# A change to a kernel

A Trainium2 kernel in raw Bass. Each change is traced through the code before it is run; then its result is given, and at the end why.

## The inputs

From the reference program:

~~~python
D_MODEL = 1024
BATCH = 1
SEQ = 512
DEPTH = 1
HEAD_DIM = 64
A_HEADS = 6
A_BRANCHES = ((128, 1), (512, 4), (2048, 16))
B_HEADS = 4
B_KEY_DIM = 32
B_VAL_DIM = 64
B_GATE_RANK = 16
B_GATE_TAU = 16.0
B_CHUNK = 16
C_HEADS = 6
C_BLOCK = 256
C_TOPK = 3
C_QCHUNK = 16
REL_BUCKETS = 32
REL_MAX_DIST = 2048
D_FF = 4 * D_MODEL
EPS = 1e-6
NEG_INF = -1e30
A_WIDTH = A_HEADS * HEAD_DIM
B_QK = B_HEADS * B_KEY_DIM
B_WIDTH = B_HEADS * B_VAL_DIM
C_WIDTH = C_HEADS * HEAD_DIM
MIX_WIDTH = A_WIDTH + B_WIDTH + C_WIDTH
IN_SIZES = (A_WIDTH, A_WIDTH, A_WIDTH, B_QK, B_QK, B_WIDTH, B_WIDTH, B_GATE_RANK, C_WIDTH, C_WIDTH, C_WIDTH)
IN_WIDTH = sum(IN_SIZES)
D_RNN = 1280
RNN_BLOCK = 64
N_RNN_BLOCKS = D_RNN // RNN_BLOCK
CONV_WIDTH = 4
LRU_C = 8.0
N_HEADS_MLA = 16
QK_NOPE = 64
QK_ROPE = 32
V_HEAD = 64
Q_LORA = 384
KV_LORA = 256
ROPE_THETA = 10000.0
Q_BLOCK = 128
D_FF_2 = 2816
FFN_CONV = 3
D_IN = D_RNN + Q_LORA + KV_LORA + QK_ROPE + 2 * D_MODEL
def setup_inputs(seed=0):
    out = dict(first_inputs(seed))
    for name, value in second_inputs(seed + 1).items():
        if name != "x":
            out[name + "_2"] = value
    return out
def setup_inputs(seed=0):
    import zlib
    import numpy as np
    out = dict(_drawn_inputs(seed))
    spreads = {}
    factors = {'norm1_w': 3.622,
     'gla_b_a': 4.137,
     'gla_norm_w': 8.0,
     'norm2_w': 3.366,
     'final_norm_w': 2.829,
     'b_ada_2': 3.409,
     'norm1_g_2': 8.0,
     'conv_b_2': 7.486,
     'b_gate_a_2': 64.0,
     'b_gate_x_2': 64.0,
     'q_norm_g_2': 8.0,
     'w_uq_2': 3.319,
     'kv_norm_g_2': 8.0,
     'norm2_g_2': 8.0,
     'ffn_conv_b_2': 33.593,
     'final_g_2': 7.708}
    for name, (base, spread) in spreads.items():
        noise = np.random.default_rng([zlib.crc32(name.encode()), seed]).standard_normal(out[name].shape)
        drawn = base * np.exp(spread * noise) if base else spread * noise
        out[name] = __import__('jax').numpy.asarray(drawn.astype(out[name].dtype))
    for name, factor in factors.items():
        out[name] = (out[name] * factor).astype(out[name].dtype)
    return out
~~~

## The kernel

This version passes the check below. Parts that the changes do not touch are left out, as marked.

~~~python
import math
from contextlib import ExitStack
import numpy as np
import concourse.bass as bass
from concourse import mybir
F32 = mybir.dt.float32
F32R = mybir.dt.float32r
I32 = mybir.dt.int32
ACT = mybir.ActivationFunctionType
ALU = mybir.AluOpType
AX_X = mybir.AxisListType.X
ds = bass.ds
P = 128
SEQ = 512
D_MODEL = 1024
KT = D_MODEL // P
# ... lines 17 to 23 left out
B_HEADS, B_KEY, B_VAL, B_RANK, B_TAU = 4, 32, 64, 16, 16.0
REL_BUCKETS, REL_MAX_DIST = 32, 2048
A_W, C_W, B_QK, B_W = A_HEADS * HEAD_DIM, C_HEADS * HEAD_DIM, B_HEADS * B_KEY, B_HEADS * B_VAL
COL_AQ, COL_AK, COL_AV = 0, A_W, 2 * A_W
COL_B = 3 * A_W
COL_CQ = COL_B + 2 * B_QK + 2 * B_W + B_RANK
COL_CK, COL_CV = COL_CQ + C_W, COL_CQ + 2 * C_W
NB_B = 7
PAIRS = (A_HEADS + C_HEADS) // 2
TAB = SEQ + P
GLA_GROUP = 4
GLA_GROUPS = B_VAL // GLA_GROUP
FF_GROUPS = 4 * D_MODEL // D_MODEL
# ... lines 37 to 39 left out
RT = D_RNN // P
LOG_TERMS = tuple(range(17, 0, -2))
N_MLA, NOPE, ROPE, VH, Q_LORA, KV_LORA = 16, 64, 32, 64, 384, 256
QKD = NOPE + ROPE
QT, KVT = Q_LORA // P, KV_LORA // P
ROPE_THETA = 10000.0
D_FF2, FFN_CONV = 2816, 3
FT = D_FF2 // P
COL_LAT, COL_ROPE, COL_GATE = D_RNN, D_RNN + Q_LORA + KV_LORA, D_RNN + Q_LORA + KV_LORA + ROPE
DOWN_KS = (8, 7, 7)
RNN_KS = (5, 5)
VEC_GROUPS = [
    [("norm1_w", 8), ("norm2_w", 8), ("final_norm_w", 8), ("gla_norm_w", 2), ("gla_b_a", 1), ("norm1_g_2", 8),
     ("q_norm_g_2", 3), ("kv_norm_g_2", 2), ("norm2_g_2", 8), ("final_g_2", 8), ("c_2", 8),
     ("conv_b_2", 10), ("b_gate_a_2", 10), ("b_gate_x_2", 10), ("lru_param_2", 10)],
    [("conv_w_2", 40), ("b_ada_2", 48)],
    [("ffn_conv_w0", 44), ("ffn_conv_w1", 44)],
    [("ffn_conv_w2", 44), ("ffn_conv_b_2", 44)],
]
VEC = {}
VEC_ROWS = []
_at = 0
for _g in VEC_GROUPS:
    VEC_ROWS.append((_at, sum(n for _, n in _g)))
    for _name, _n in _g:
        VEC[_name] = _at
        _at += _n
N_VEC = _at
C_IDENT, C_STRIP = 0, P
# ... lines 69 to 85 left out
    scale = math.sqrt(HEAD_DIM)
# ... lines 87 to 102 left out
def repeat(eng, n, body):
    if n == 1:
        body(0)
    elif n > 1:
        with eng.Fori(0, n) as i:
            body(i)
def peeled(eng, n, body):
    body(0)
    repeat(eng, n - 1, lambda i: body(i + 1))
class Steps:
    def __init__(self, eng, sem):
        self.eng, self.sem, self.before, self.k, self.at, self.inside = eng, sem, 0, 0, 0, False
# ... lines 115 to 117 left out
        self.k, self.at, self.per, self.inside = 0, per * i, per, True
    def leave(self, rounds):
        assert self.k == self.per, (self.k, self.per)
        self.before, self.k, self.at, self.inside = self.before + self.per * rounds, 0, 0, False
# ... lines 122 to 127 left out
    blocks = 0
    def __init__(self, nb, ks=(KT,), counted=True):
        assert counted or nb % 2 == 0
        self.n0, self.b0, self.nb, self.ks = Phase.slots, Phase.blocks, nb, ks
        Phase.slots += nb * len(ks)
        Phase.blocks += nb * counted
    def slot(self, n):
        return (self.n0 + n) % 2
    def bank(self, b):
        return (self.b0 + b) % 2
def hybrid_stack(nc, io, out):
    Phase.slots = Phase.blocks = 0
    ctx = ExitStack()
    with ctx:
        sems = {}
        def S(name):
            if name not in sems:
                sems[name] = ctx.enter_context(nc.semaphore(name))
            return sems[name]
# ... lines 147 to 155 left out
        xT = keep("xT", [P, KT, SEQ])
        actH = keep("actH", [P, KT, SEQ], F32R)
        actL = keep("actL", [P, KT, SEQ], F32R)
        Wraw = [keep(f"Wraw{i}", [P, KT, P]) for i in range(2)]
        WH = [keep(f"WH{i}", [P, KT, P], F32R) for i in range(2)]
        WL = [keep(f"WL{i}", [P, KT, P], F32R) for i in range(2)]
        const = keep("const", [P, N_CONST])
        ones = keep("ones", [P, P])
        vec = keep("vec", [P, N_VEC])
        cact = keep("cact", [P, KT])
        mod = keep("mod", [P, 6 * KT])
# ... lines 167 to 170 left out
        T = [keep(f"T{i}", [P, SEQ]) for i in range(6)]
        R = top[0]
        END = nc.sbuf_usable_end
        ident = const[:, C_IDENT:C_IDENT + P]
# ... lines 175 to 194 left out
        xn, vrows, onehot, maskt, relb, tabs, wa2 = region([
            ("xn", [P, TB, D_MODEL], F32), ("vrows", [P, len(VEC_GROUPS), P], F32), ("onehot", [REL_BUCKETS, TAB], F32),
            ("maskt", [2 * PAIRS, TAB], F32), ("relb", [REL_BUCKETS, 2 * PAIRS], F32), ("tabs", [2 * PAIRS, TAB], F32),
            ("wa2", [B_RANK, B_QK], F32)], R + size(bT.shape))
# ... lines 199 to 213 left out
        yout, yrow = region([("yout", [P, KT, SEQ], F32), ("yrow", [P, TB, D_MODEL], F32)])
        ps = ctx.enter_context(nc.psum_tensor("ps", [P, 8, SEQ], F32))
        tab_dram = nc.dram_tensor("tab_dram", [2 * PAIRS, TAB], F32, kind="Internal").ap()
        strip_dram = nc.dram_tensor("strip_dram", [2 * PAIRS, P, SEQ], F32, kind="Internal").ap()
        bv_dram = nc.dram_tensor("bv_dram", [B_W, SEQ], F32, kind="Internal").ap()
        gB = Phase(NB_B)
        gQK = Phase(4 * PAIRS // 2)
        gV = Phase(PAIRS)
        gOut = Phase(KT)
        gFF = [(Phase(KT, counted=False), Phase(KT, counted=False)) for _ in range(FF_GROUPS)]
        gX = Phase(RT)
# ... lines 225 to 229 left out
        gPM = Phase(KT)
        gOut2 = Phase(KT)
        gUp = Phase(2 * FT, counted=False)
        gDown = Phase(KT, DOWN_KS)
        s_raw = [S("raw0_loaded"), S("raw1_loaded")]
        s_hi, s_lo = S("weights_high"), S("weights_low")
        s_mm = S("block_multiplied")
        s_ev = S("block_evacuated")
        def wcols(name, rows0, kts):
            return io[name][rows0:rows0 + kts * P, :].rearrange("(k p) c -> p k c", p=P)
# ... lines 240 to 242 left out
        for ph, dmas in ([(gB, 1), (gQK, 1), (gV, 1), (gOut, 3)] + [(g, 1) for pair in gFF for g in pair]
                         + [(gX, 1), (gGate, 1), (gLat, 1), (gRope, 3), (gPR, 1), (gHead, 4), (gPM, 1), (gOut2, 1),
                            (gUp, 1), (gDown, 1)]):
# ... lines 246 to 249 left out
        def landed(ph, j, i=0, per=2):
# ... lines 251 to 263 stand in the diff
        def _(sp):
            def load(n, slot, pieces):
                if not isinstance(n, int) or n >= 2:
                    sp.wait_ge(s_lo, n - 1)
                for dst, src in pieces:
                    sp.dma_start(dst, src).then_inc(s_raw[slot], 16)
            def stream(ph, per, rounds, piece, first=0):
                def body(i):
# ... lines 272 to 282 stand in the diff
                    if name.startswith("ffn_conv_w"):
                        src = io["ffn_conv_w_2"][int(name[-1])]
                    elif name == "conv_w_2":
                        src = io[name].rearrange("k c -> (k c)")
                    else:
                        src = io[name]
                    sp.dma_start(vrows[r:r + n, g, :], src.rearrange("(r c) -> r c", c=P)).then_inc(S("vec_loaded"), 16)
                    r += n
# ... lines 291 to 299 stand in the diff
                slot = gQK.slot(j)
                load(gQK.n0 + c, slot, [(Wraw[slot][:], w_in[:, :, ds(P * i + bases[j], P)])])
# ... lines 302 to 439 left out
            for k in DOWN_KS:
                downs.append(wcols("w_down_2", r * P, k))
# ... lines 442 to 450 stand in the diff
                pool.wait_ge(s_hi, n + 1)
                nc.gpsimd.tensor_tensor(WL[slot][:, 0:kts, :], Wraw[slot][:, 0:kts, :],
                                        WH[slot][:, 0:kts, :].bitcast(F32), ALU.subtract).then_inc(s_lo, 1)
            def lows(ph, per, rounds, first=0, extra=0):
                def body(i):
                    for j in range(per):
                        low((per + extra) * i + (ph.n0 + first + j), ph.slot(first + j), ph.ks[(first + j) % len(ph.ks)])
# ... lines 458 to 508 left out
                        def body(p, ph=ph):
                            for j in range(2):
                                low(2 * FF_SLOTS * o + 2 * p + (ph.n0 + j), ph.slot(j))
# ... lines 512 to 532 left out
        def _(act):
            own = Steps(act, S("scalar_steps"))
            A = nc.scalar.activation
            def high(ph, j, n, loaded, kts=KT):
                act.wait_ge(*loaded)
                if not isinstance(n, int) or n >= 2:
                    act.wait_ge(s_mm, n - 1)
                slot = ph.slot(j)
                A(WH[slot][:, 0:kts, :], Wraw[slot][:, 0:kts, :], ACT.Copy).then_inc(s_hi, 1)
            def highs(ph, per, rounds, first=0):
                def body(i):
                    for j in range(per):
                        high(ph, first + j, per * i + (ph.n0 + first + j), landed(ph, first + j, i, per),
                             ph.ks[(first + j) % len(ph.ks)])
                repeat(act, rounds, body)
            def ff_high(ph, j, o, p, at=0):
# ... lines 549 to 566 stand in the diff
                for k in range(tiles):
# ... lines 568 to 583 stand in the diff
            act.wait_ge(s_ev, gB.b0 + NB_B)
            A(bT[:, 4:6, :], bT[:, 4:6, :], ACT.Silu).then_inc(S("gla_silu"), 1)
# ... lines 586 to 651 left out
            def pair(p):
                a_step(2 * p + 2, 0)
                a_step(2 * p + 3, 1)
                pair_high("a", p, actH)
            repeat(act, PAIRS - 1, pair)
# ... lines 657 to 667 stand in the diff
            def relu(ph, o, gi, p, j):
                b = 2 * FF_SLOTS * o + 2 * p + (ph.b0 + j)
                f = 2 * KT * o + 2 * p + (KT * gi + j)
                act.wait_ge(s_mm, 2 * FF_SLOTS * o + 2 * p + (ph.n0 + j + 1))
# ... lines 672 to 680 left out
            def ff_group(o):
                for gi in range(2):
                    one, two = gFF[gi]
                    nxt = gFF[gi + 1][0] if gi == 0 else None
                    def first(p, one=one, gi=gi):
                        for j in range(2):
                            ff_high(one, j, o, p + 1)
                            relu(one, o, gi, p, j)
                        for j in range(2):
                            square_high(o, gi, p, j)
                    (repeat if o or gi else peeled)(act, KT // 2 - 1, first)
                    for j in range(2):
                        ff_high(two, j, o, 0)
# ... lines 694 to 715 stand in the diff
            norm_highs("n4", KT, lambda k: actH[:, k, :], lambda k: mod[:, k:k + 1])
# ... lines 717 to 739 left out
                def body(i):
                    for j in range(2):
                        if ahead:
                            high(gGate, 2 + j, 2 * i + (gGate.n0 + 2 + j), landed(gGate, 2 + j, i))
                        else:
                            high(gLat, j, gLat.n0 + j, landed(gLat, j))
                        act.wait_ge(s_mm, 2 * i + (gGate.n0 + j + 1))
                        A(dst[:, ds(2 * i + (j - t0), 1), :].rearrange("p a t -> p (a t)"), ps[:, gGate.bank(j), :],
                          ACT.Sigmoid).then_inc(S("gate_evacuated"), 1)
                        if rnn:
                            rnn_sigmoids(2 * i, j)
                    if rnn:
                        rnn_rest(2 * i)
# ... lines 753 to 827 left out
            def pm_round(p):
                for j in range(2):
                    sem, v = landed(gPM, 2 + j)
# ... lines 831 to 833 left out
            repeat(act, KT // 2 - 1, pm_round)
# ... lines 835 to 846 stand in the diff
                    act.wait_ge(S("up_low"), t - 1)
                A(act2[:, j, :], cg[:, j, :], ACT.Silu).then_inc(S("up_silu"), 1)
# ... lines 849 to 851 left out
            def up_round(p):
                for j in range(2):
                    for h in range(2):
                        sem, v = landed(gUp, 2 * j + 2 + h)
                        high(gUp, h, 4 * p + (gUp.n0 + 2 * j + 2 + h), (sem, 32 * p + v))
                    up_parts(2 * p + j, j)
                    up_high(2 * p + j, j)
# ... lines 859 to 863 left out
            for h in range(2):
                high(gDown, h, gDown.n0 + h, landed(gDown, h), DOWN_KS[h])
# ... lines 866 to 878 stand in the diff
            V = nc.vector
            def vcol(name, k=0):
                return vec[:, VEC[name] + k:VEC[name] + k + 1]
            def copies(ph, per, rounds, dst, first=0, after=0):
                def body(i):
                    for j in range(per):
                        n = per * i + (ph.n0 + first + j)
# ... lines 886 to 897 stand in the diff
                                       ).then_inc(S("norm_scaled"), 1)
            def norm_split(name, tiles, src, gain, dstL, dstH, shift=None, by=None):
# ... lines 900 to 909 left out
            def norm_parts(name, *args, **kw):
                dve.wait_ge(*N(name, "root", 1))
                own.done(V.reciprocal(rstd[:], rstd[:]))
                norm_split(name, *args, **kw)
            def low(name, k, dstL, dstH, shift):
                dve.wait_ge(*N(name, "high", k + 1))
                t = T[2 + k % 4][:]
                if shift is None:
                    V.tensor_tensor(dstL(k), t, dstH(k).bitcast(F32), ALU.subtract).then_inc(S("norm_low"), 1)
# ... lines 919 to 930 stand in the diff
                q = slice(h * TAB // 2, (h + 1) * TAB // 2)
                V.scalar_tensor_tensor(tabs[:, q], ps[0:2 * PAIRS, 3 + h, 0:TAB // 2], math.sqrt(HEAD_DIM), maskt[:, q],
                                       ALU.mult, ALU.add).then_inc(S("tabs_ready"), 1)
# ... lines 934 to 1031 left out
            def pair(p):
                own.enter(p, 2 * TB)
                a_head(2 * p + 2, 0, p + 1)
                a_head(2 * p + 3, 1, p + 1)
                pair_low("a", p, actL, actH)
# ... lines 1037 to 1043 stand in the diff
            dve.wait_ge(S("c_ready"), 1)
            sp0, sp1, sp2 = nsp[:, 0, :], nsp[:, 1, :], nsp[:, 2, :]
# ... lines 1046 to 1070 left out
            def by_two(body):
                return lambda q: (body(2 * q, 0), body(2 * q + 1, 1))
            def ff_group(o):
                for gi in range(2):
                    one, two = gFF[gi]
                    def first(p, h, one=one, gi=gi):
                        for j in range(2):
                            f = 2 * KT * o + 2 * p + (KT * gi + j)
                            dve.wait_ge(S("hid_relu"), f + 1)
                            if not isinstance(f, int) or f >= 2:
                                dve.wait_ge(S("hid_low"), f - 1)
                            V.tensor_tensor(T[2 + j][:], T[j][:], T[j][:], ALU.mult).then_inc(S("hid_squared"), 1)
                        for j in range(2):
                            f = 2 * KT * o + 2 * p + (KT * gi + j)
                            dve.wait_ge(S("hid_high"), f + 1)
                            u = lambda t: t[:, ds(2 * p + (KT * gi + j), 1), :].rearrange("p a t -> p (a t)")
                            V.tensor_tensor(u(UL), T[2 + j][:], u(UH).bitcast(F32), ALU.subtract).then_inc(S("hid_low"), 1)
# ... lines 1088 to 1108 stand in the diff
                                     ALU.add))
            own.done(V.scalar_tensor_tensor(gainA[:, 0, :], mod[:, KT:2 * KT], 1.0,
                                            vec[:, VEC["norm1_g_2"]:VEC["norm1_g_2"] + KT], ALU.add, ALU.mult))
            V.tensor_tensor(gainA[:, 0, :], gainA[:, 0, :], vec[:, VEC["final_norm_w"]:VEC["final_norm_w"] + KT], ALU.mult
                            ).then_inc(S("mod_ready"), 1)
# ... lines 1114 to 1233 left out
                V.tensor_tensor(Qp[:, par, :], ps[:, 0, :], CS[:], ALU.mult).then_inc(S("m_q_ready"), 1)
# ... lines 1235 to 1250 left out
            def pm_round(i):
                for j in range(2):
# ... lines 1253 to 1258 left out
                    V.tensor_tensor(T[j][:], T[j][:], m(gR), ALU.add).then_inc(S("merged"), 1)
                for j in range(2):
                    m = lambda t: t[:, ds(2 * i + j, 1), :].rearrange("p a t -> p (a t)")
# ... lines 1262 to 1276 stand in the diff
            def ffn_conv(t, j, h, dst, sem):
                dve.wait_ge(s_mm, 2 * t + (gUp.n0 + h + 1))
# ... lines 1279 to 1294 left out
            def up_round(p):
                own.enter(p, 8)
                up_pair(2 * p, 0)
# ... lines 1298 to 1312 stand in the diff
            def three(o, wh, wl, ah, al, first, last):
                MM(o, wh, ah, start=first, stop=False)
                MM(o, wh, al, start=False, stop=False)
                return MM(o, wl, ah, start=False, stop=last)
            def block_product(ph, n, j, q, actin, k0, ready, evac, after=None):
                kts, last = ph.ks[q], q == len(ph.ks) - 1
                slot, bank = ph.slot(len(ph.ks) * j + q), ph.bank(j)
                pe.wait_ge(s_lo, n + 1)
                if q == 0:
                    for sem, v in evac:
                        pe.wait_ge(sem, v)
                for k in range(kts):
                    if ready is not None:
                        pe.wait_ge(*ready(k0 + k))
                    mm = three(ps[:, bank, :], WH[slot][:, k, :], WL[slot][:, k, :], actin(0, k0 + k), actin(1, k0 + k),
                               q == 0 and k == 0, last and k == kts - 1)
                    if k == kts - 1:
                        mm.then_inc(s_mm, 1)
                    if after is not None:
                        after(k)
            def free(b):
                return [(s_ev, b - 1)] if not isinstance(b, int) or b >= 2 else []
            def products(ph, per, rounds, actin, ready=None, first=0, evac=free):
                nk = len(ph.ks)
                def body(i):
                    for j in range(per):
                        k0 = 0
                        for q in range(nk):
# ... lines 1341 to 1364 stand in the diff
                mm = MM(ps[0:2 * PAIRS, 3 + h, 0:TAB // 2], relb[:], onehot[:, h * TAB // 2:(h + 1) * TAB // 2],
                        start=True, stop=True)
            mm.then_inc(S("tabs_made"), 1)
# ... lines 1368 to 1374 stand in the diff
            def gla_sums(g, par):
# ... lines 1376 to 1453 left out
            for i in range(TB):
                turn("a", LP, 2 * PAIRS - 1, 1, i, False)
# ... lines 1456 to 1503 stand in the diff
                pe.wait_ge(s_ev, t + (gX.b0 + j + 1))
# ... lines 1505 to 1579 left out
            m_head(N_MLA - 1, 1, N_MLA // 2 - 1, more=False)
# ... lines 1581 to 1600 stand in the diff
                    pe.wait_ge(S("rows_ready"), k - 1)
                for t in range(TB):
                    mm = nc.tensor.transpose(ps[:, 4 + k % 2, t * P:(t + 1) * P], yout[:, k, t * P:(t + 1) * P], ident)
# ... lines 1604 to 1614 left out
    arrays, io = {}, {}
# ... lines 1616 to 1619 left out
        io[name] = ap if name in WITHOUT_LAYERS or name.startswith("const") else ap[0]
# ... lines 1621 to 1628 left out
~~~

## The check

Each version is built for the chip and then run in the instruction-level simulator with its race detector on. The run must end, and the outputs must be finite and agree with the reference within bounds. A version can fail by a data race, a semaphore race, a deadlock, NaN or inf, wrong values, a read of memory that it has not written, or a refusal by the build. The simulator fills memory that was never written with NaN and refuses most reads of bytes that still belong to an earlier tile.

## Change 1, to the kernel above

~~~diff
--- before.py
+++ after.py
@@ -251,13 +251,18 @@
             slot = ph.slot(j)
             k = len([x for x in range(j + 1) if ph.slot(x) == slot])
             return s_raw[slot], i * (16 * loads[ph] * (per // 2)) + (slot_base[ph][slot] + 16 * loads[ph] * k)
-        norms = [("n1", KT, 1), ("n2", KT, 1), ("n3", KT, 0), ("n4", KT, 1), ("nq", QT, 1), ("nkv", KVT, 1),
-                 ("n5", KT, 1), ("n6", KT, 0)]
+        norms = [("n1", KT, 1, 0), ("n2", KT, 1, 1), ("n3", KT, 0, 1), ("n4", KT, 1, 1), ("nq", QT, 1, 0),
+                 ("nkv", KVT, 1, 0), ("n5", KT, 1, 1), ("n6", KT, 0, 1)]
         def N(name, kind, v):
-            for other, tiles, split in norms:
+            apart = kind in ("squared", "added")
+            if name == "n4" and apart:
+                return S("n4_" + kind), v
+            for other, tiles, split, running in norms:
                 if other == name:
                     return S("norm_" + kind), v
-                v += {"root": 1, "squared": tiles, "summed": tiles, "done": tiles * (1 - split)}.get(kind, tiles * split)
+                if other != "n4" or not apart:
+                    v += {"root": 1, "squared": tiles, "added": (tiles - 1) * running, "summed": 1 if running else tiles,
+                          "done": tiles * (1 - split)}.get(kind, tiles * split)
         FF_SLOTS = 2 * KT
         block = ctx.enter_context(nc.Block())
         @block.sync
@@ -272,11 +277,17 @@
                     for j in range(per):
                         slot = ph.slot(first + j)
                         load(per * i + (ph.n0 + first + j), slot, piece(i, j, slot))
-                (repeat if ph.n0 else peeled)(sp, rounds, body)
+                repeat(sp, rounds, body)
             def cols(view, kts, at):
                 return lambda i, j, slot: [(Wraw[slot][:, 0:kts, :], view[:, :, ds(at(i, j), P)])]
-            sp.dma_start(xn[:], io["x"][0].rearrange("(t p) d -> p t d", p=P)).then_inc(S("x_loaded"), 16)
             sp.dma_start(const[:], io["const_tile"]).then_inc(S("const_loaded"), 16)
+            x_rows = io["x"][0].rearrange("(t p) d -> p t d", p=P)
+            for h in range(2):
+                q = slice(h * D_MODEL // 2, (h + 1) * D_MODEL // 2)
+                sp.dma_start(xn[:, :, q], x_rows[:, :, q]).then_inc(S("x_loaded"), 16)
+            w_in = wcols("w_in", 0, KT)
+            b_cols = cols(w_in, KT, lambda i, j: 2 * P * i + (COL_B + P * j))
+            stream(gB, 2, 1, b_cols)
             for g, names in enumerate(VEC_GROUPS):
                 r = 0
                 for name, n in names:
@@ -291,9 +302,7 @@
             for dst, src in ((onehot, io["const_onehot"]), (maskt, io["const_mask"]), (relb, io["rel_bias"]),
                              (wa2, io["gla_w_a2"])):
                 sp.dma_start(dst[:], src).then_inc(S("tables_loaded"), 16)
-            w_in = wcols("w_in", 0, KT)
-            b_cols = cols(w_in, KT, lambda i, j: 2 * P * i + (COL_B + P * j))
-            stream(gB, 2, NB_B // 2, b_cols)
+            stream(gB, 2, NB_B // 2 - 1, cols(w_in, KT, lambda i, j: 2 * P * i + (COL_B + 2 * P + P * j)), first=2)
             stream(gB, 1, 1, cols(w_in, KT, lambda i, j: COL_B + P * (NB_B - 1)), first=NB_B - 1)
             bases = (COL_AQ, COL_AK, COL_CQ, COL_CK)
             def qk_load(c, i, j):
@@ -442,9 +451,12 @@
                 r += k
             stream(gDown, 2 * len(DOWN_KS), KT // 2, lambda i, j, slot: [
                 (Wraw[slot][:, 0:DOWN_KS[j % 3], :], downs[j % 3][:, :, ds(2 * P * i + P * (j // 3), P)])])
-            sp.wait_ge(S("rows_ready"), KT)
-            sp.dma_start(out[0].rearrange("(t p) d -> p t d", p=P), yrow[:]).then_inc(S("stored"), 16)
-            sp.wait_ge(S("stored"), 16)
+            y_rows = out[0].rearrange("(t p) d -> p t d", p=P)
+            for h in range(KT // 2):
+                q = slice(2 * P * h, 2 * P * (h + 1))
+                sp.wait_ge(S("rows_ready"), 2 * h + 2)
+                sp.dma_start(y_rows[:, :, q], yrow[:, :, q]).then_inc(S("stored"), 16)
+            sp.wait_ge(S("stored"), 16 * (KT // 2))
         @block.gpsimd
         def _(pool):
             def low(n, slot, kts=KT):
@@ -549,18 +561,22 @@
                 per = FF_SLOTS
                 sem, v = landed(ph, j)
                 high(ph, j, 2 * FF_SLOTS * o + 2 * p + (ph.n0 + j), (sem, 16 * per * o + 16 * p + v))
-            def squares(name, tiles, src, scale=None, mid=None, behind=None):
+            def squares(name, tiles, src, there=None):
                 for k in range(tiles):
+                    if there is not None:
+                        act.wait_ge(*there(k))
                     if k >= 2:
                         act.wait_ge(*N(name, "summed", k - 1))
-                    elif behind is not None:
-                        act.wait_ge(*N(behind, "summed", KT - 1 + k))
-                    A(T[k % 2][:], src(k), ACT.Square, **({} if scale is None else {"scale": scale(k)})
-                      ).then_inc(S("norm_squared"), 1)
-                    if k == 1 and mid is not None:
-                        mid()
-            def root(name, tiles, dim, dst=None, bank=2):
-                act.wait_ge(*N(name, "summed", tiles))
+                    A(T[k % 2][:], src(k), ACT.Square).then_inc(S("norm_squared"), 1)
+            def square(name, k, j, there, at=0, acc=5, weight=None):
+                act.wait_ge(*there)
+                if not isinstance(k, int) or k >= 3:
+                    act.wait_ge(*N(name, "added", k - 2))
+                A(T[acc if isinstance(k, int) and k == 0 else at + j][:], xT[:, ds(k, 1), :].rearrange("p a t -> p (a t)"),
+                  ACT.Square, **({} if weight is None else {"scale": vec[:, ds(k + VEC[weight], 1)]})
+                  ).then_inc(N(name, "squared", 0)[0], 1)
+            def root(name, sums, dim, dst=None, bank=2):
+                act.wait_ge(*N(name, "summed", sums))
                 A((rstd if dst is None else dst)[:], ps[:, bank, :], ACT.Sqrt, bias=epsc, scale=1.0 / dim
                   ).then_inc(S("norm_root"), 1)
             def norm_highs(name, tiles, dsts, shift=None):
@@ -568,16 +584,11 @@
                     act.wait_ge(*N(name, "scaled", k + 1))
                     A(dsts(k), T[2 + k % 4][:], ACT.Copy if shift is None else ACT.Identity,
                       **({} if shift is None else {"bias": shift(k)})).then_inc(S("norm_high"), 1)
-            def norm_parts(name, tiles, src, dim, dsts, shift=None):
-                squares(name, tiles, src)
-                root(name, tiles, dim)
-                if dsts is not None:
-                    norm_highs(name, tiles, dsts, shift)
             highs(gB, 2, 1)
-            act.wait_ge(S("vecs_turned"), len(VEC_GROUPS))
-            act.wait_ge(S("x_turned"), KT)
+            squares("n1", KT, lambda k: xT[:, k, :], lambda k: (S("x_turned"), k + 1))
             act.wait_ge(S("const_loaded"), 16)
-            norm_parts("n1", KT, lambda k: xT[:, k, :], D_MODEL, lambda k: actH[:, k, :])
+            root("n1", KT, D_MODEL)
+            norm_highs("n1", KT, lambda k: actH[:, k, :])
             highs(gB, 2, NB_B // 2 - 1, first=2)
             highs(gB, 1, 1, first=NB_B - 1)
             highs(gQK, 2, 1)
@@ -657,11 +668,19 @@
             for i in range(TB):
                 a_turned(2 * PAIRS - 1, 1, i)
             pair_high("a", PAIRS - 1, actH)
-            highs(gOut, 2, KT // 2 - 1, first=2)
-            ff_high(gFF[0][0], 0, 0, 0)
-            ff_high(gFF[0][0], 1, 0, 0)
-            act.wait_ge(s_ev, gOut.b0 + KT)
-            norm_parts("n2", KT, lambda k: xT[:, k, :], D_MODEL, lambda k: actH[:, k, :])
+            def out_squares(name, ph, next_high):
+                def body(i, last=False):
+                    for j in range(2):
+                        if last:
+                            next_high(j)
+                        else:
+                            high(ph, 2 + j, 2 * i + (ph.n0 + 2 + j), landed(ph, 2 + j, i))
+                        square(name, 2 * i + j, j, (s_ev, 2 * i + (ph.b0 + j + 1)))
+                peeled(act, KT // 2 - 1, body)
+                body(KT // 2 - 1, True)
+            out_squares("n2", gOut, lambda j: ff_high(gFF[0][0], j, 0, 0))
+            root("n2", 1, D_MODEL)
+            norm_highs("n2", KT, lambda k: actH[:, k, :])
             A(cact[:], vec[:, VEC["c_2"]:VEC["c_2"] + KT], ACT.Silu).then_inc(S("c_ready"), 1)
             own.done(A(nsp[:, 1, :], vec[:, VEC["lru_param_2"]:VEC["lru_param_2"] + RT], ACT.Abs))
             A(nsp[:, 1, :], nsp[:, 1, :], ACT.Exp, scale=-1.0).then_inc(S("lru_exp"), 1)
@@ -694,22 +713,28 @@
                         relu(one, o, gi, KT // 2 - 1, j)
                     for j in range(2):
                         square_high(o, gi, KT // 2 - 1, j)
-                    def second(p, two=two):
+                    last = o == FF_GROUPS // 2 - 1 and gi == 1
+                    def second(p, two=two, last=last):
                         for j in range(2):
                             ff_high(two, j, o, p + 1)
-                    repeat(act, KT // 2 - 1, second)
+                            if last:
+                                final_squares(p, j)
+                    (peeled if last else repeat)(act, KT // 2 - 1, second)
                     if gi == 0:
                         for j in range(2):
                             ff_high(nxt, j, o, 0)
+            def final_squares(p, j):
+                there = (S("x_added"), 2 * p + (KT * (FF_GROUPS - 1) + j + 1))
+                square("n3", 2 * p + j, j, there)
+                square("n4", 2 * p + j, j, there, 2, 4, "final_norm_w")
             ff_group(0)
             for j in range(2):
                 ff_high(gFF[0][0], j, 1, 0)
             ff_group(1)
-            highs(gX, 2, 1)
-            act.wait_ge(S("x_added"), KT * FF_GROUPS)
-            squares("n3", KT, lambda k: xT[:, k, :])
-            squares("n4", KT, lambda k: xT[:, k, :], lambda k: vec[:, VEC["final_norm_w"] + k:VEC["final_norm_w"] + k + 1],
-                    lambda: root("n3", KT, D_MODEL), "n3")
+            for j in range(2):
+                high(gX, j, gX.n0 + j, landed(gX, j))
+                final_squares(KT // 2 - 1, j)
+            root("n3", 1, D_MODEL)
             act.wait_ge(S("n4_mean"), 1)
             A(r4[:], r2[:], ACT.Sqrt, bias=epsc, scale=1.0 / D_MODEL).then_inc(S("norm_root"), 1)
             act.wait_ge(S("mod_ready"), 1)
@@ -835,12 +860,10 @@
             highs(gOut2, 2, 1)
             for j in range(2):
                 merged_high(KT // 2 - 1, j)
-            highs(gOut2, 2, KT // 2 - 1, first=2)
-            highs(gUp, 2, 1)
-            act.wait_ge(s_ev, gOut2.b0 + KT)
+            out_squares("n5", gOut2, lambda j: high(gUp, j, gUp.n0 + j, landed(gUp, j)))
+            root("n5", 1, D_MODEL)
             act.wait_ge(S("mod_ready"), 2)
-            norm_parts("n5", KT, lambda k: xT[:, k, :], D_MODEL, lambda k: actH[:, k, :],
-                       shift=lambda k: mod[:, 3 * KT + k:3 * KT + k + 1])
+            norm_highs("n5", KT, lambda k: actH[:, k, :], lambda k: mod[:, 3 * KT + k:3 * KT + k + 1])
             def up_parts(t, j):
                 act.wait_ge(S("up_gate"), t + 1)
                 if not isinstance(t, int) or t >= 2:
@@ -866,13 +889,19 @@
             up_parts(FT - 1, 1)
             up_high(FT - 1, 1)
             n = len(DOWN_KS)
-            highs(gDown, 2 * n - 2, 1, first=2)
-            def down_round(i):
+            def down_round(i, last=False):
                 for j in range(2 * n):
-                    high(gDown, j, 2 * n * i + (gDown.n0 + 2 * n + j), landed(gDown, 2 * n + j, i, 2 * n), DOWN_KS[j % n])
-            repeat(act, KT // 2 - 1, down_round)
-            act.wait_ge(s_ev, gDown.b0 + KT)
-            norm_parts("n6", KT, lambda k: xT[:, k, :], D_MODEL, None)
+                    if not (last and j >= 2 * n - 2):
+                        high(gDown, 2 + j, 2 * n * i + (gDown.n0 + 2 + j), landed(gDown, 2 + j, i, 2 * n), DOWN_KS[(2 + j) % n])
+                    if j % n == n - 1:
+                        square("n6", 2 * i + j // n, j // n, (s_ev, 2 * i + (gDown.b0 + j // n + 1)))
+            peeled(act, KT // 2 - 1, down_round)
+            down_round(KT // 2 - 1, True)
+            root("n6", 1, D_MODEL)
+            for k in range(KT):
+                act.wait_ge(S("y_turned"), k + 1)
+                A(yrow[:, :, k * P:(k + 1) * P], ps[:, 4 + k % 2, :].rearrange("p (t f) -> p t f", f=P), ACT.Copy
+                  ).then_inc(S("rows_ready"), 1)
         @block.vector
         def _(dve):
             own = Steps(dve, S("vector_steps"))
@@ -886,12 +915,24 @@
                         dve.wait_ge(s_mm, n + 1)
                         V.tensor_copy(dst(i, j), ps[:, ph.bank(first + j), :]).then_inc(s_ev, 1)
                 repeat(dve, rounds, body)
-            def adds(ph, per=1):
+            def add_square(name, k, j, at=0, acc=5):
+                if isinstance(k, int) and k == 0:
+                    return
+                dve.wait_ge(*N(name, "squared", k + 1))
+                if not isinstance(k, int) or k >= 2:
+                    dve.wait_ge(*N(name, "added", k - 1))
+                V.tensor_tensor(T[acc][:], T[acc][:], T[at + j][:], ALU.add).then_inc(N(name, "added", 0)[0], 1)
+            def adds(ph, name, gate=None, per=1):
                 def body(i):
                     for j in range(2):
                         dve.wait_ge(s_mm, 2 * per * i + (ph.n0 + per * (j + 1)))
                         x = xT[:, ds(2 * i + j, 1), :].rearrange("p a t -> p (a t)")
-                        V.tensor_tensor(x, ps[:, ph.bank(j), :], x, ALU.add).then_inc(s_ev, 1)
+                        if gate is None:
+                            V.tensor_tensor(x, ps[:, ph.bank(j), :], x, ALU.add).then_inc(s_ev, 1)
+                        else:
+                            V.scalar_tensor_tensor(x, ps[:, ph.bank(j), :], mod[:, ds(2 * i + (gate + j), 1)], x,
+                                                   ALU.mult, ALU.add).then_inc(s_ev, 1)
+                        add_square(name, 2 * i + j, j)
                 return body
             def norm_scaled(name, k, src, gain, by):
                 V.scalar_tensor_tensor(T[2 + k % 4][:], src(k), gain(k), by[:], ALU.mult, ALU.mult
@@ -919,12 +960,12 @@
                 else:
                     V.scalar_tensor_tensor(dstL(k), t, shift(k), dstH(k).bitcast(F32), ALU.add, ALU.subtract
                                            ).then_inc(S("norm_low"), 1)
+            for k in range(KT):
+                dve.wait_ge(S("x_transposed"), k + 1)
+                V.tensor_copy(xT[:, k, :], ps[:, 6 + k % 2, :]).then_inc(S("x_turned"), 1)
             for g, (at, n) in enumerate(VEC_ROWS):
                 dve.wait_ge(S("vec_transposed"), g + 1)
                 V.tensor_copy(vec[:, at:at + n], ps[:, 2 + g, 0:n]).then_inc(S("vecs_turned"), 1)
-            for k in range(KT):
-                dve.wait_ge(S("x_transposed"), k + 1)
-                V.tensor_copy(xT[:, k, :], ps[:, 6 + k % 2, :]).then_inc(S("x_turned"), 1)
             dve.wait_ge(S("tabs_made"), 1)
             dve.wait_ge(S("tables_loaded"), 64)
             for h in range(2):
@@ -1037,7 +1078,7 @@
             repeat(dve, PAIRS - 1, pair)
             own.leave(PAIRS - 1)
             pair_low("a", PAIRS - 1, actL, actH)
-            repeat(dve, KT // 2, adds(gOut))
+            peeled(dve, KT // 2, adds(gOut, "n2"))
             dve.wait_ge(s_ev, gOut.b0 + KT)
             norm_parts("n2", KT, lambda k: xT[:, k, :], lambda k: vcol("norm2_w", k), lambda k: actL[:, k, :],
                        lambda k: actH[:, k, :])
@@ -1088,21 +1129,25 @@
                         for j in range(2):
                             ada_chunk(o, gi, 0, p, j, h)
                     (repeat if o or gi else peeled)(dve, KT // 4, by_two(first))
-                    def second(p, h, two=two, gi=gi):
+                    last = o == FF_GROUPS // 2 - 1 and gi == 1
+                    def second(p, h, two=two, gi=gi, last=last):
                         for j in range(2):
                             dve.wait_ge(s_mm, 2 * FF_SLOTS * o + 2 * p + (two.n0 + j + 1))
                             x = xT[:, ds(2 * p + j, 1), :].rearrange("p a t -> p (a t)")
                             dve.wait_ge(S("x_added"), KT * (2 * o + gi)) if gi or not isinstance(o, int) or o else None
                             V.tensor_tensor(x, ps[:, two.bank(j), :], x, ALU.add).then_inc(S("x_added"), 1)
                             ada_chunk(o, gi, 1, p, j, h)
-                    repeat(dve, KT // 4, by_two(second))
+                            if last:
+                                add_square("n3", 2 * p + j, j)
+                                add_square("n4", 2 * p + j, j, 2, 4)
+                    (peeled if last else repeat)(dve, KT // 4, by_two(second))
             ff_group(0)
             ff_group(1)
             dve.wait_ge(S("x_added"), KT * FF_GROUPS)
             dve.wait_ge(*N("n3", "root", 1))
             own.done(V.reciprocal(rstd[:], rstd[:]))
             own.done(V.tensor_tensor(r2[:], rstd[:], rstd[:], ALU.mult))
-            dve.wait_ge(*N("n4", "summed", KT))
+            dve.wait_ge(*N("n4", "summed", 1))
             V.tensor_tensor(r2[:], ps[:, 4, :], r2[:], ALU.mult).then_inc(S("n4_mean"), 1)
             dve.wait_ge(S("ada_summed"), 1)
             own.done(V.tensor_tensor(mod[:, 0:2 * KT], ps[:, 3, 0:2 * KT], vec[:, VEC["b_ada_2"]:VEC["b_ada_2"] + 2 * KT],
@@ -1262,15 +1307,7 @@
                     dve.wait_ge(S("merged_high"), 2 * i + (j + 1))
                     V.tensor_tensor(m(actL), T[j][:], m(actH).bitcast(F32), ALU.subtract).then_inc(S("merged_low"), 1)
             peeled(dve, KT // 2, pm_round)
-            def gated_adds(ph, gate, per=1):
-                def body(i):
-                    for j in range(2):
-                        dve.wait_ge(s_mm, 2 * per * i + (ph.n0 + per * (j + 1)))
-                        x = xT[:, ds(2 * i + j, 1), :].rearrange("p a t -> p (a t)")
-                        V.scalar_tensor_tensor(x, ps[:, ph.bank(j), :], mod[:, ds(2 * i + (gate + j), 1)], x,
-                                               ALU.mult, ALU.add).then_inc(s_ev, 1)
-                return body
-            repeat(dve, KT // 2, gated_adds(gOut2, 2 * KT))
+            peeled(dve, KT // 2, adds(gOut2, "n5", 2 * KT))
             dve.wait_ge(s_ev, gOut2.b0 + KT)
             norm_parts("n5", KT, lambda k: xT[:, k, :], lambda k: gainA[:, 1, k:k + 1], lambda k: actL[:, k, :],
                        lambda k: actH[:, k, :], shift=lambda k: mod[:, 3 * KT + k:3 * KT + k + 1])
@@ -1298,15 +1335,11 @@
                 up_pair(2 * p + 1, 1)
             repeat(dve, FT // 2, up_round)
             own.leave(FT // 2)
-            repeat(dve, KT // 2, gated_adds(gDown, 5 * KT, len(DOWN_KS)))
+            peeled(dve, KT // 2, adds(gDown, "n6", 5 * KT, len(DOWN_KS)))
             dve.wait_ge(s_ev, gDown.b0 + KT)
             dve.wait_ge(*N("n6", "root", 1))
             own.done(V.reciprocal(rstd[:], rstd[:]))
             norm_plain(lambda k: xT[:, k, :], lambda k: vcol("final_g_2", k), lambda k: yout[:, k, :])
-            for k in range(KT):
-                dve.wait_ge(S("y_turned"), k + 1)
-                V.tensor_copy(yrow[:, :, k * P:(k + 1) * P], ps[:, 4 + k % 2, :].rearrange("p (t f) -> p t f", f=P)
-                              ).then_inc(S("rows_ready"), 1)
         @block.tensor
         def _(pe):
             MM = nc.tensor.matmul
@@ -1341,24 +1374,39 @@
                             block_product(ph, per * nk * i + (ph.n0 + nk * (first + j) + q), first + j, q, actin, k0,
                                           ready if j == 0 else None, evac(per * i + (ph.b0 + first + j)))
                             k0 += ph.ks[q]
-                (repeat if ph.b0 else peeled)(pe, rounds, body)
+                repeat(pe, rounds, body)
             x_in = lambda part, k: (actH, actL)[part][:, k, :]
             def mean_square(name, tiles, bank=2):
                 for k in range(tiles):
                     pe.wait_ge(*N(name, "squared", k + 1))
                     MM(ps[:, bank, :], ones[:], T[k % 2][:], start=(k == 0), stop=(k == tiles - 1)
                        ).then_inc(S("norm_summed"), 1)
+            def norm_sum(name, acc=5, bank=2):
+                pe.wait_ge(*N(name, "added", KT - 1))
+                MM(ps[:, bank, :], ones[:], T[acc][:], start=True, stop=True).then_inc(S("norm_summed"), 1)
+            def pair_product(ph, n, actin, ready, evac, order=range(KT)):
+                pe.wait_ge(s_lo, n + 2)
+                for j in range(2):
+                    for sem, v in evac(j):
+                        pe.wait_ge(sem, v)
+                for at, k in enumerate(order):
+                    pe.wait_ge(*ready(k))
+                    for j in range(2):
+                        mm = three(ps[:, ph.bank(j), :], WH[ph.slot(j)][:, k, :], WL[ph.slot(j)][:, k, :], actin(0, k),
+                                   actin(1, k), at == 0, at == KT - 1)
+                        if at == KT - 1:
+                            mm.then_inc(s_mm, 1)
             pe.wait_ge(S("const_loaded"), 16)
-            pe.wait_ge(S("vec_loaded"), 16 * sum(len(g) for g in VEC_GROUPS))
-            for g, (at, n) in enumerate(VEC_ROWS):
-                nc.tensor.transpose(ps[:, 2 + g, 0:n], vrows[0:n, g, :], ident[0:n, 0:n]).then_inc(S("vec_transposed"), 1)
-            pe.wait_ge(S("x_loaded"), 16)
             for k in range(KT):
+                pe.wait_ge(S("x_loaded"), 16 if k < KT // 2 else 32)
                 if k >= 2:
                     pe.wait_ge(S("x_turned"), k - 1)
                 for t in range(TB):
                     mm = nc.tensor.transpose(ps[:, 6 + k % 2, t * P:(t + 1) * P], xn[:, t, k * P:(k + 1) * P], ident)
                 mm.then_inc(S("x_transposed"), 1)
+            pe.wait_ge(S("vec_loaded"), 16 * sum(len(g) for g in VEC_GROUPS))
+            for g, (at, n) in enumerate(VEC_ROWS):
+                nc.tensor.transpose(ps[:, 2 + g, 0:n], vrows[0:n, g, :], ident[0:n, 0:n]).then_inc(S("vec_transposed"), 1)
             pe.wait_ge(S("tables_loaded"), 64)
             pe.wait_ge(S("vecs_turned"), len(VEC_GROUPS))
             for h in range(2):
@@ -1368,7 +1416,8 @@
             pe.wait_ge(S("ones_set"), 1)
             mean_square("n1", KT)
             n1 = lambda k: N("n1", "low", k + 1)
-            products(gB, 2, NB_B // 2, x_in, n1)
+            pair_product(gB, gB.n0, x_in, n1, lambda j: [])
+            products(gB, 2, NB_B // 2 - 1, x_in, first=2)
             products(gB, 1, 1, x_in, first=NB_B - 1)
             pe.wait_ge(s_ev, gB.b0 + NB_B)
             MM(ps[:, 2, :], wa2[:], bT[0:B_RANK, NB_B - 1, :], start=True, stop=True).then_inc(S("gla_z"), 1)
@@ -1456,48 +1505,42 @@
                 if i == 1:
                     a_weigh(2 * PAIRS - 2, 0, PAIRS - 1)
             a_weigh(2 * PAIRS - 1, 1, PAIRS - 1)
-            pe.wait_ge(S("gla_low"), 2)
-            pe.wait_ge(S("a_low"), PAIRS)
-            products(gOut, 2, KT // 2, x_in)
-            mean_square("n2", KT)
+            pair_product(gOut, gOut.n0, x_in, lambda k: (S("a_low"), k + 1) if k < PAIRS else (S("gla_low"), k + 1 - PAIRS),
+                         lambda j: free(gOut.b0 + j), [*range(PAIRS, KT), *range(PAIRS)])
+            products(gOut, 2, KT // 2 - 1, x_in, first=2)
+            norm_sum("n2")
             n2 = lambda k: N("n2", "low", k + 1)
             def ff_group(o):
                 for gi in range(2):
                     one, two = gFF[gi]
                     hid = lambda part, k, gi=gi: (UH, UL)[part][:, KT * gi + k, :]
-                    def first(p, one=one, gi=gi):
+                    blocks = KT * (2 * o + gi)
+                    n = 2 * FF_SLOTS * o
+                    def first(p, one=one, blocks=blocks, n=n):
                         for j in range(2):
-                            f = 2 * KT * o + 2 * p + (KT * gi + j)
-                            prev = [(S("hid_relu"), f - 1)] if not isinstance(f, int) or f >= 2 else []
-                            if gi or not isinstance(o, int) or o:
-                                prev.append((S("x_added"), KT * (2 * o + gi)))
-                            else:
-                                prev.append((s_ev, gOut.b0 + KT))
-                            block_product(one, 2 * FF_SLOTS * o + 2 * p + (one.n0 + j), j, 0, x_in, 0,
-                                          n2 if j == 0 else None, prev)
-                    (repeat if o or gi else peeled)(pe, KT // 2, first)
-                    def second(p, two=two, gi=gi, hid=hid):
+                            block_product(one, 2 * p + (n + one.n0 + j), j, 0, x_in, 0, None,
+                                          [(S("hid_relu"), 2 * p + (blocks + j - 1))])
+                    pair_product(one, n + one.n0, x_in, n2, lambda j: [(S("x_added"), blocks - 1 + j) if blocks
+                                                                       else (s_ev, gOut.b0 + KT - 1 + j)])
+                    repeat(pe, KT // 2 - 1, lambda p: first(p + 1))
+                    def second(p, two=two, hid=hid, blocks=blocks, n=n):
                         for j in range(2):
-                            a = KT * (2 * o + gi) + 2 * p + j
-                            prev = [(S("x_added"), a - 1)] if not isinstance(a, int) or a >= 2 else []
-                            prev.append((S("hid_relu"), 2 * KT * o + KT * (gi + 1)))
-                            block_product(two, 2 * FF_SLOTS * o + 2 * p + (two.n0 + j), j, 0, hid, 0,
-                                          (lambda k: (S("hid_low"), 2 * KT * o + (KT * gi + k + 1))) if j == 0 else None,
-                                          prev)
-                    (repeat if o or gi else peeled)(pe, KT // 2, second)
+                            block_product(two, 2 * p + (n + two.n0 + j), j, 0, hid, 0, None,
+                                          [(S("x_added"), 2 * p + (blocks + j - 1))])
+                    pair_product(two, n + two.n0, hid, lambda k: (S("hid_low"), blocks + k + 1),
+                                 lambda j: [(S("hid_relu"), blocks + KT - 1 + j)])
+                    repeat(pe, KT // 2 - 1, lambda p: second(p + 1))
             ff_group(0)
             ff_group(1)
-            pe.wait_ge(S("x_added"), KT * FF_GROUPS)
-            mean_square("n3", KT)
-            mean_square("n4", KT, 4)
+            norm_sum("n3")
+            norm_sum("n4", 4, 4)
             pe.wait_ge(S("ada_used"), 1 + 2 * KT * FF_GROUPS)
             for bank, m0, m1 in ((3, 0, 2 * KT), (5, 2 * KT, 6 * KT)):
                 for m in range(m0, m1):
                     mm = MM(ps[:, bank, m - m0:m - m0 + 1], adaacc[:, m * P:(m + 1) * P], ones[:, 0:1], start=True, stop=True)
                 mm.then_inc(S("ada_summed"), 1)
             n4 = lambda k: N("n4", "low", k + 1)
-            x_free = lambda b: free(b) if not isinstance(b, int) or b >= gX.b0 + 2 else [(S("x_added"), KT * FF_GROUPS)]
-            products(gX, 2, 1, x_in, n4, evac=x_free)
+            pair_product(gX, gX.n0, x_in, n4, lambda j: [(S("x_added"), KT * FF_GROUPS - 1 + j)])
             products(gX, 2, RT // 2 - 1, x_in, first=2)
             def rnn_gate(t, j):
                 pe.wait_ge(S(f"rnn_weights{j}"), t * 32 + 64)
@@ -1581,20 +1624,20 @@
             for i in range(TB):
                 turn("m", LP2, N_MLA - 1, 1, i, True)
             m_weigh(N_MLA - 1, 1, N_MLA // 2 - 1)
-            products(gPM, 2, KT // 2, y_in, lambda k: (S("m_low"), k + 1), evac=lambda b: [(s_ev, b - 1)])
-            products(gOut2, 2, KT // 2, x_in, lambda k: (S("merged_low"), k + 1), evac=lambda b: [(s_ev, b - 1)])
-            mean_square("n5", KT)
+            pair_product(gPM, gPM.n0, y_in, lambda k: (S("m_low"), k + 1),
+                         lambda j: [(S("m_q_ready"), N_MLA), (S("m_v_ready"), N_MLA)])
+            products(gPM, 2, KT // 2 - 1, y_in, first=2, evac=seen)
+            pair_product(gOut2, gOut2.n0, x_in, lambda k: (S("merged_low"), k + 1), lambda j: seen(gOut2.b0 + j))
+            products(gOut2, 2, KT // 2 - 1, x_in, first=2, evac=seen)
+            norm_sum("n5")
             def up_round(p):
                 for h in range(2):
-                    prev = [(s_ev, gOut2.b0 + KT)]
-                    if not isinstance(p, int) or p > 0:
-                        prev.append((S(("up_gate", "up_value")[h]), p))
-                    block_product(gUp, 2 * p + (gUp.n0 + h), h, 0, x_in, 0,
-                                  (lambda k: N("n5", "low", k + 1)) if h == 0 else None, prev)
-            peeled(pe, FT, up_round)
+                    block_product(gUp, 2 * p + (gUp.n0 + h), h, 0, x_in, 0, None, [(S(("up_gate", "up_value")[h]), p)])
+            pair_product(gUp, gUp.n0, x_in, lambda k: N("n5", "low", k + 1), lambda j: [(s_ev, gOut2.b0 + KT - 1 + j)])
+            repeat(pe, FT - 1, lambda p: up_round(p + 1))
             products(gDown, 2, KT // 2, y_in, lambda k: (S("up_low"), k + 1),
                      evac=lambda b: [(s_ev, b - 1), (S("up_value"), FT)])
-            mean_square("n6", KT)
+            norm_sum("n6")
             for k in range(KT):
                 pe.wait_ge(*N("n6", "done", k + 1))
                 if k >= 2:
~~~

### Trace

1. Hunks in diff order.
- `norms`/`N`: adds a `running` field, a kind "added", and separate semaphores for n4 squared/added.
- SP start: `const` is loaded first. `x` is loaded as two column halves, both incrementing `x_loaded`. The first gB pair is loaded before the vectors, and the next gB pairs have `first=2`.
- SP end: four stores on `stored`.
- ACT: `squares` gets `there`. New `square` uses T[0], T[1], T[5] (n4: T[2], T[3], T[4]). `root` takes a sum count.
- ACT: `out_squares` for n2 and n5, `final_squares` for n3 and n4, a new `down_round`, and the yrow copies move to ACT.
- DVE: `add_square`, gated `adds`, x turned before the vectors.
- PE: `norm_sum`, `pair_product`, x transposed before the vectors, and new evacuation waits for gOut, gFF, gX, gPM, gOut2 and gUp.

2. Offsets in `N`. "summed" goes n1 8, n2 1, n3 1, n4 1. DVE waits `N("n4", "summed", 1)` = 8+1+1+1 = 11, and PE has made 11 increments by then. "added" is 0 for n1 and 7 for n2, so n3 starts at 7. n4's squared and added are skipped in both the offset and the shared increments. The counts agree.

3. SP gB loads. The first stream gives n=0,1 as ints, so there is no `s_lo` wait. The second gives n=2i+2+j at column COL_B+2P+P*j+2P*i, with i=0,1, so n=2..5. The last is n=6. All seven blocks are covered, and n=2 waits `s_lo` 1, so its raw slot is free.

4. The x load. SP issues
`for h in range(2): ... sp.dma_start(xn[:, :, q], x_rows[:, :, q]).then_inc(S("x_loaded"), 16)`
with no wait between the two. PE does `pe.wait_ge(S("x_loaded"), 16 if k < KT // 2 else 32)` and then transposes `xn[:, t, k*P:(k+1)*P]`. For k=0..3 that reads columns 0..511, which are written by DMA h=0. Can value 16 be reached without DMA h=0 being complete? The Trainium skill (DMA: Bandwidth & Descriptors) says that each of up to 16 engines posts its own +1, that completion is not FIFO per issuing engine, and that two DMAs in flight on one semaphore can let the wait for the first pass on the second's early increments. Example: 12 increments from h=0 plus 4 from h=1 makes 16 while four engines' shares of h=0 are missing.

5. Could anything else close step 4? Before this wait PE waits only for `const_loaded` 16, and that DMA also says nothing about x. SP has no wait between the halves. `x_turned` depends on these same transposes. Nothing closes it: the wait for 16 can be met by increments of either DMA. For k≥4 the wait for 32 is the full total and is sound.

6. Other shared DMA semaphores. `stored` is waited only at 64, the total of four. `vec_loaded` and `tables_loaded` are waited at their totals. Each store waits `rows_ready` 2h+2, from in-order ACT copies. These close.

7. Startup PSUM. x uses banks 6 and 7, with the `x_turned` k-1 guard. Vectors use 2..5. The tables in 3 and 4, and the n1 sum in 2, come after PE's `vecs_turned` wait. gB's first pair uses banks 0 and 1, which nothing printed used earlier. This is clean.

8. `square`/`add_square`, n2. k=0 writes T[5], k=1 T[1], k=2 T[0]. DVE at k=1 waits squared 2, adds T[1] and makes added 1. k=3 rewrites T[1] after added≥1, which is that add. k=7 waits added 5, the add of k=5. PE's `norm_sum` waits added 7. T[5] is overwritten by `norm_scaled` only after the root, which waits for the sum. The buffers are protected.

9. Deadlock in `out_squares`. ACT order is high(2), square 0, high(3), square 1. high(2) needs block 0 multiplied, and square 0 needs its evacuation. DVE evacuates each tile before waiting for its square, so PE's banks are released. i=1,2 bring highs to block 7, and the last body loads the next phase's pair. There is no cycle.

10. n3/n4. DVE's `peeled(dve, 2, by_two(second))` yields p=0..3. ACT does p=0..2 in `peeled`, then p=3 with gX. The threshold 2p+24+j+1 runs 25..32, matching `x_added`. The n4 buffers T[2], T[3] were last used for the hidden values, read by DVE before `x_added` and by ACT itself. Whether `ada_chunk` touches T[4] or T[5] lies in lines left out.

11. `down_round`. i=0 does highs 2..7, i=1 does 8..13, i=2 does 14..19, and the last does 20..23. That is 24 slots with the two earlier ones. Before square 2i+1, high 6i+7 needs slot 6i+5 multiplied, which needs tile 2i-1 evacuated. DVE did that evacuation before waiting on square 2i-1. No cycle.

12. `pair_product` in FF. The "one" pair waits `x_added` blocks-1+j: with blocks=8, 7 means tile 6 is evacuated, which held the same bank. For the "two" pair, `hid_relu` blocks+7+j frees banks of blocks 6 and 7. In later rounds first(p+1), the first trip waits blocks+1, so block 0 is relued. gUp's 7+j tail of gOut2 has the same parity. The two accumulators of a pair lie in different banks, so their start flags do not disturb each other.

13. gOut's order [6,7,0..5] waits `gla_low` 1,2 and then `a_low` 1..6. The start flag follows position, not k, so this is right. `seen` is defined in no printed line, and no verdict is drawn from it. `m_q_ready` and `m_v_ready` have most of their producers left out, so the gPM evacuation stays unjudged.

14. Weighing. The running sums, pair products and reordered loads hold in the printed lines. The `x_loaded` wait for 16 does not. It is present on every schedule as an ambiguous wait, and it is met at the kernel's first transposes. The bytes it would expose are a consequence, but the fault itself is in the semaphore: two unordered DMAs can each supply the count. The forecast is a semaphore race on `x_loaded`. The unseen `seen` and `ada_chunk` are lesser risks.

Verdict before the run: it fails with a semaphore race (chance of passing: 12 in 100).

### Result

The version failed with a semaphore race.

~~~text
SemaphoreRace: PE (I-6732) waits for semaphore $107 x_loaded >= 16, which can be met by SP (I-131) (incremented it to 16) and also by SP (I-132) (incremented it to 32): on hardware the wait may pass after either.
~~~

## Trying a fix

Step 4 found it: SP's I-131 and I-132 are the two half loads, and PE's I-6732 is the `>= 16` wait, which either can satisfy. Each half needs its own semaphore, since a wait between the loads would serialise them.

~~~diff
--- before.py
+++ after.py
@@ -285,5 +285,5 @@
             for h in range(2):
                 q = slice(h * D_MODEL // 2, (h + 1) * D_MODEL // 2)
-                sp.dma_start(xn[:, :, q], x_rows[:, :, q]).then_inc(S("x_loaded"), 16)
+                sp.dma_start(xn[:, :, q], x_rows[:, :, q]).then_inc(S(f"x{h}_loaded"), 16)
             w_in = wcols("w_in", 0, KT)
             b_cols = cols(w_in, KT, lambda i, j: 2 * P * i + (COL_B + P * j))
@@ -1399,5 +1399,5 @@
             pe.wait_ge(S("const_loaded"), 16)
             for k in range(KT):
-                pe.wait_ge(S("x_loaded"), 16 if k < KT // 2 else 32)
+                pe.wait_ge(S("x0_loaded" if k < KT // 2 else "x1_loaded"), 16)
                 if k >= 2:
                     pe.wait_ge(S("x_turned"), k - 1)
~~~

Each wait for 16 now counts one DMA's whole increment: tiles 0 to 3 read only the first half, tiles 4 to 7 only the second. The cost is one more semaphore. The printed waits on `stored`, `vec_loaded` and `tables_loaded` use full totals. The remaining risk is a fault that the early stop hid, such as the undisplayed `seen` or other users of T[4] and T[5]; the printed counts agree, so a pass is likely. Chance of passing: 83 in 100.

The patched version passed the check.

The pass confirms that a semaphore per half closes the race; the patched version was not run on a chip. The patch cures the fault: both loads still go out with no wait between them, and tiles 0 to 3 still need only the first. It gives up nothing of the change and costs one more semaphore. The risks named for `seen`, T[4] and T[5] rested on left-out lines, and no fault showed there.

## Why change 1 failed

The deciding rule is in the Trainium skill's DMA page: two DMAs in flight on one semaphore can let the wait meant for the earlier one pass on the later one's increments. Before the change one DMA loaded all of `x`, and 16 was its full count, which protected the transposes. A chip would be exposed too: the page reports stale partitions on trn2 from this pattern. Stale `xn` was not shown by a run here.

The trace in hindsight. Step 4 decided it, with the right lines and the right rule; step 5 excluded any other ordering, and step 6 separated the waits on full totals. The recounts hold: summed 8+1+1+1 = 11, `x_added` 25..32, and 24 down slots as 2 + 6 + 6 + 6 + 4. The pass of the patched version settles, for the simulator only, the doubts about `seen`, `ada_chunk` and the gPM evacuation in steps 10 and 13, which rested on left-out lines.

To carry over. When one DMA is split into several that share a semaphore with no wait between them, check each wait below the full total: it proves no particular piece has landed, so each piece waited for separately needs its own semaphore, or the later piece must be issued only after a wait for the earlier one's full count.
